# One layer mixing windowed attention, pooling and a state-space scan, plus FFN

A Trainium2 kernel in Tile, and a series of changes to it. Each change is traced through the code, then its result is given.

The kernel runs one layer over 512 tokens of width 1024: it normalises the input, computes a pooling branch, three attention groups and a chunked state-space branch, merges them through sigmoid gates, and ends with a gated feed-forward block and a last normalisation by `final_g`. Products with the weights are three float32r matmuls over high and low parts; each weight job is fetched into `wraw` and split into `wspl`, both with two slots per tag. The main loop prepares coming jobs, then runs a job body, and bodies call `step()`, which resumes every iterator in `running` and starts one from `waiting`. `manual_schedule` keeps TensorE, ScalarE, VectorE and GpSimd in written order, while waits between engines follow from tile accesses. Most intermediates share the 55 slots of tag "t", and the decay tiles `als` share three slots of tag "al".

## The inputs

The reference program's inputs, by name, type and shape:

~~~text
x: float32 [1, 512, 1024]
rel_bias: float32 [32, 18]
ln1_g: float32 [1, 1024]
w_in: float32 [1, 1024, 10128]
b_gate: float32 [1, 3072]
w_a: float32 [1, 384, 1024]
pool_w: float32 [1, 4, 256, 256]
pool_scale: float32 [1, 1024]
w_b: float32 [1, 1024, 1024]
ssd_conv_w: float32 [1, 4, 1536]
ssd_conv_b: float32 [1, 1536]
ssd_dt_bias: float32 [1, 16]
ssd_a_log: float32 [1, 16]
ssd_d: float32 [1, 16]
ssd_norm_w: float32 [1, 1024]
w_c: float32 [1, 1024, 1024]
w_o: float32 [1, 1024, 1024]
ln2_g: float32 [1, 1024]
ffn_w_up: float32 [1, 1024, 5632]
ffn_conv_w: float32 [1, 3, 5632]
ffn_conv_b: float32 [1, 5632]
ffn_w_down: float32 [1, 2816, 1024]
final_g: float32 [1024]
~~~

## The kernel

This version passes the check below.

~~~python
import math
from contextlib import ExitStack
import numpy as np
import concourse.bass as bass
import concourse.tile as tile
from concourse import mybir
from concourse._compat import with_exitstack
F32 = mybir.dt.float32
F32R = mybir.dt.float32r
AF = mybir.ActivationFunctionType
OP = mybir.AluOpType
AX = mybir.AxisListType
P = 128
S = 512
D = 1024
KD = D // P
EPS = 1e-6
HEADS = 6
DH = 64
AW = 1152
GROUPS = ((128, 1), (512, 4), (2048, 16))
BUCKETS = 32
MAXDIST = 2048
NEG = -1e30
SH = 16
DFF = 2816
KF = DFF // P
C_Q, C_K, C_V = 0, AW, 2 * AW
C_POOL = 3 * AW
C_Z = C_POOL + D
C_XBC = C_Z + D
C_DT = C_XBC + 1536
C_GATE = C_DT + SH
R_OFF = (0, 384, 640)
R_LEN = (384, 256, 256)
R_ALL = 896
STEPS = (1, 1, 4)
def _bucket(dist):
    half = BUCKETS // 2
    if dist < half:
        return dist
    large = half + int(math.log(dist / half) / math.log(MAXDIST / half) * (BUCKETS - half))
    return min(large, BUCKETS - 1)
def _constants():
    eye = np.eye(P, dtype=np.float32)
    flip = np.ascontiguousarray(eye[::-1])
    tri = np.triu(np.ones((P, P), np.float32))
    hot = np.zeros((BUCKETS + 1, R_ALL), np.float32)
    for (window, dil), off, n, zero, step in zip(GROUPS, R_OFF, R_LEN, (255, 127, 127), STEPS):
        for j in range(n):
            rel = (zero - j) // step
            if (zero - j) % step == 0 and 0 <= rel <= window // dil:
                hot[_bucket(rel * dil), off + j] = 1.0
            else:
                hot[BUCKETS, off + j] = NEG
    ramp = np.ones((4, 16), np.float32)
    for g in range(4):
        w = 2 << g
        for t in range(w):
            ramp[g, t] = w / (t + 1.0)
    return {"c_eye": eye, "c_flip": flip, "c_tri": tri, "c_hot": hot, "c_ramp": ramp}
class Job:
    def __init__(self, parts, k, c, body):
        self.parts, self.k, self.c, self.body = parts, k, c, body
        self.raw = self.split = None
        self.late = False
@with_exitstack
def trunk(ctx: ExitStack, tc, out, x, rel_bias, ln1_g, w_in, b_gate, w_a, pool_w, pool_scale, w_b,
          ssd_conv_w, ssd_conv_b, ssd_dt_bias, ssd_a_log, ssd_d, ssd_norm_w, w_c, w_o, ln2_g,
          ffn_w_up, ffn_conv_w, ffn_conv_b, ffn_w_down, final_g, c_eye, c_flip, c_tri, c_hot, c_ramp):
    nc = tc.nc
    act, dve, pool, pe, sp = nc.scalar, nc.vector, nc.gpsimd, nc.tensor, nc.sync
    x, w_in, w_a, w_b, w_c, w_o = x[0], w_in[0], w_a[0], w_b[0], w_c[0], w_o[0]
    w_up, w_down = ffn_w_up[0], ffn_w_down[0]
    out = out[0]
    cpool = ctx.enter_context(tc.tile_pool(name="const", bufs=1))
    rows = ctx.enter_context(tc.tile_pool(name="rows", bufs=1))
    wraw = ctx.enter_context(tc.tile_pool(name="wraw", bufs=2))
    wspl = ctx.enter_context(tc.tile_pool(name="wspl", bufs=2))
    upool = ctx.enter_context(tc.tile_pool(name="upool", bufs=1))
    big = ctx.enter_context(tc.tile_pool(name="big", bufs=NBIG))
    alp = ctx.enter_context(tc.tile_pool(name="alp", bufs=3))
    tiny = ctx.enter_context(tc.tile_pool(name="tiny", bufs=8))
    psum = ctx.enter_context(tc.tile_pool(name="psum", bufs=4, space=bass.MemoryType.PSUM))
    dram = ctx.enter_context(tc.tile_pool(name="dram", bufs=1, space=bass.MemoryType.DRAM))
    if ORDERED:
        ctx.enter_context(tc.manual_schedule(engines=ORDERED))
    def T(name, dt=F32, shape=(P, S)):
        return big.tile(list(shape), dt, name=name, tag="t")
    def A(name):
        return alp.tile([P, S], F32, name=name, tag="al")
    def MM(name):
        return psum.tile([P, S], F32, name=name, tag="mm")
    def SM(name):
        return psum.tile([P, S], F32, name=name, tag="sm")
    def small(name, shape, dt=F32):
        return tiny.tile(list(shape), dt, name=name, tag="tiny")
    eye = cpool.tile([P, P], F32, name="eye")
    tri = cpool.tile([P, P], F32, name="tri")
    ones = cpool.tile([P, P], F32, name="ones")
    waiting, running = [], []
    def step():
        for it in list(running):
            try:
                next(it)
            except StopIteration:
                running.remove(it)
        if waiting:
            it = waiting.pop(0)
            running.append(it)
            try:
                next(it)
            except StopIteration:
                running.remove(it)
    def after(n, it):
        for _ in range(n):
            yield
        yield from it
    def finish():
        while waiting or running:
            step()
    def fetch(job, cuts=1):
        raw = job.raw = wraw.tile([P, job.k, job.c], F32, name="raw", tag="raw")
        at = 0
        for src in job.parts:
            n = src.shape[-1] // cuts
            for i in range(cuts):
                sp.dma_start(raw[:, :, at:at + n], src[:, :, i * n:(i + 1) * n])
                at += n
    def split(job, cuts=1):
        k, c = job.k, job.c
        h = wspl.tile([P, k, c], F32R, name="wh", tag="wh")
        l = wspl.tile([P, k, c], F32R, name="wl", tag="wl")
        w = c // cuts
        for i in range(cuts):
            o = slice(i * w, (i + 1) * w)
            act.copy(h[:, :, o], job.raw[:, :, o])
            dve.tensor_sub(l[:, :, o], job.raw[:, :, o], h[:, :, o].bitcast(F32))
        job.split = h, l
    def wsrc(w, k0, k1, c0, c1):
        return w[k0 * P:k1 * P, c0:c1].rearrange("(k p) c -> p k c", p=P)
    def mm3(ps, wh, wl, xh, xl, ks, first=True, last=True, flip=False):
        n, total = 0, 3 * len(ks)
        for a, b in ((wh, xh), (wh, xl), (wl, xh)):
            for k in ks:
                l, r = (b(k), a(k)) if flip else (a(k), b(k))
                pe.matmul(ps, l, r, start=first and n == 0, stop=last and n == total - 1)
                n += 1
    def chunk_a(ps, ws, j, xh, xl, ks, lo=0, hi=S, k0=0):
        wh, wl = ws
        mm3(ps[:, lo:hi], lambda k: wh[:, k0 + k, j * P:(j + 1) * P],
            lambda k: wl[:, k0 + k, j * P:(j + 1) * P],
            lambda k: xh(k)[:, lo:hi], lambda k: xl(k)[:, lo:hi], ks)
    def jobs_a(w, c0, count, xh, xl, nk, evac, width=256):
        per = width // P
        for i in range(0, count, per):
            def body(ws, i=i):
                for j in range(per):
                    ps = MM("pa")
                    chunk_a(ps, ws, j, xh, xl, range(nk))
                    evac(i + j, ps)
                    if nk > 4 or j % 2:
                        step()
            yield Job([wsrc(w, 0, nk, c0 + i * P, c0 + i * P + width)], nk, width, body)
    def jobs_b(parts_of, c, xh, xl, nk, evac, kstep=4, mk=None, blocks=range(4), tail=0):
        acc = {}
        starts = list(range(0, nk, kstep))
        held = []
        def use(k0, k1, ws, tb):
            wh, wl = ws
            mm3(acc[tb][:, :c], lambda k: wh[:, k - k0, :], lambda k: wl[:, k - k0, :],
                lambda k: xh(k, tb), lambda k: xl(k, tb), range(k0, k1),
                k0 == 0, k1 == nk, flip=True)
        for n, k0 in enumerate(starts):
            k1 = min(nk, k0 + kstep)
            def body(ws, n=n, k0=k0, k1=k1):
                if n == 0:
                    for tb in blocks:
                        acc[tb] = (mk or MM)("pb")
                late = n >= len(starts) - tail
                if late:
                    held.append((k0, k1, ws))
                if late and n < len(starts) - 1:
                    return
                for tb in blocks:
                    for a in (held if late else [(k0, k1, ws)]):
                        use(*a, tb)
                    if k1 == nk:
                        evac(tb, acc[tb])
                    if tb % 2:
                        step()
            yield Job(parts_of(k0, k1), k1 - k0, c, body)
    def rstd_of(ss, cols, n):
        sq, v, r, t, r2 = (small(nme, [P, cols]) for nme in ("sq", "v", "r", "rt", "r2"))
        dve.tensor_scalar(v, ss, 1.0 / n, EPS, OP.mult, OP.add)
        act.activation(sq, v, AF.Sqrt)
        dve.reciprocal(r, sq)
        if cols == 1:
            dve.scalar_tensor_tensor(t, r, v, r, OP.mult, OP.mult)
        else:
            dve.tensor_mul(t, r, r)
            dve.tensor_mul(t, t, v)
        dve.tensor_scalar(t, t, -0.5, 1.5, OP.mult, OP.add)
        dve.tensor_mul(r2, t, r)
        return r2
    def squares(eng, src, ss):
        junk = T("junk")
        if eng is act:
            act.activation(junk, src, AF.Square, accum_out=ss)
        else:
            dve.scalar_tensor_tensor(junk, src, 1.0, src, OP.mult, OP.mult, accum_out=ss)
    def grow(src):
        g = rows.tile([P, D], F32, name="grow", tag="grow")
        sp.dma_start(g, src.partition_broadcast(P))
        return g
    def norm_squares(halves, g):
        ss, xg = small("ss", [P, 2]), T("xg")
        squares(act, halves[0], ss[:, 0:1])
        squares(dve, halves[1], ss[:, 1:2])
        pool.tensor_tensor(xg, halves[1], g[:, S:], OP.mult)
        return ss, xg
    def norm_apply(halves, g, xg, r):
        us = [T("u0"), T("u1")]
        dve.scalar_tensor_tensor(us[0], halves[0], r, g[:, :S], OP.mult, OP.mult)
        act.mul(us[1], xg, r)
        return us
    def norm_turn(us, uh, ul, tb):
        for h in range(2):
            ps = SM("uT")
            for j in range(4):
                pe.transpose(ps[:, j * P:(j + 1) * P], us[h][:, j * P:(j + 1) * P], eye)
            pv = ps.rearrange("p (j t) -> p j t", j=4)
            hh = uh[:, 4 * h:4 * h + 4, tb * P:(tb + 1) * P]
            act.copy(hh, pv)
            dve.tensor_sub(ul[:, 4 * h:4 * h + 4, tb * P:(tb + 1) * P], pv, hh.bitcast(F32))
    def norm_item(halves, g, uh, ul, tb):
        ss, xg = norm_squares(halves, g)
        s1 = small("s1", [P, 1])
        dve.tensor_tensor(s1, ss[:, 0:1], ss[:, 1:2], OP.add)
        us = norm_apply(halves, g, xg, rstd_of(s1, 1, D))
        yield
        norm_turn(us, uh, ul, tb)
    uh = upool.tile([P, KD, S], F32R, name="uh", tag="uh")
    ul = upool.tile([P, KD, S], F32R, name="ul", tag="ul")
    def uhk(k):
        return uh[:, k, :]
    def ulk(k):
        return ul[:, k, :]
    def columns(specs, name):
        total = sum(n for _, n in specs)
        r = T(name + "r")
        c = cpool.tile([P, total], F32, name=name)
        at, offs = 0, []
        for src, n in specs:
            sp.dma_start(r[at:at + n, :P], src)
            offs.append(at)
            at += n
        def turn():
            ps = SM(name + "p")
            pe.transpose(ps[:, :total], r[:total, :P], eye[:total, :total])
            dve.tensor_copy(c, ps[:, :total])
        return c, offs, turn
    bias = []
    def bias_rows():
        relb = T("relb")
        hot = [T(f"hot{i}") for i in range(2)]
        rv = [T(f"rv{i}") for i in range(2)]
        fl = T("flip")
        rd = dram.tile([HEADS, R_ALL], F32, name="rdram")
        dve.memset(relb[:, :18], 1.0)
        sp.dma_start(relb[:BUCKETS, :18], rel_bias)
        sp.dma_start(hot[0][:BUCKETS + 1, :S], c_hot[:, :S])
        sp.dma_start(hot[1][:BUCKETS + 1, :R_ALL - S], c_hot[:, S:])
        sp.dma_start(fl[:, :P], c_flip)
        yield
        yield
        def part(tiles, lo, n):
            i = lo // S
            return tiles[i][:, lo - i * S:lo - i * S + n]
        ps_r = [SM("psr0"), SM("psr1")]
        for g, (off, n) in enumerate(zip(R_OFF, R_LEN)):
            lo = off
            while lo < off + n:
                m = min(off + n, (lo // S + 1) * S) - lo
                pe.matmul(part(ps_r, lo, m)[:HEADS], relb[:BUCKETS + 1, 6 * g:6 * g + 6],
                          part(hot, lo, m)[:BUCKETS + 1], start=True, stop=True)
                lo += m
        for i in range(2):
            m = (S, R_ALL - S)[i]
            dve.tensor_copy(rv[i][:HEADS, :m], ps_r[i][:HEADS, :m])
            sp.dma_start(rd[:, i * S:i * S + m], rv[i][:HEADS, :m])
        for i in range(6):
            b = T(f"b{i}")
            spans = ((0, 256, 0),) if i < 3 else ((1, P, 0), (2, P, 256))
            for g, width, at in spans:
                src = bass.AP(tensor=rd.tensor, offset=rd.offset + R_OFF[g] + 2 * (i % 3) * R_ALL,
                              ap=[[1, P], [R_ALL, 2], [1, width]])
                sp.dma_start(b[:, at:at + 2 * width].rearrange("p (h c) -> p h c", h=2), src)
            bias.append(b)
        yield
        yield
        for b in bias:
            ps = SM("pbias")
            pe.matmul(ps, fl[:, :P], b, start=True, stop=True)
            dve.tensor_copy(b, ps)
            yield
    def bias_of(g, h):
        if g == 0:
            return bias[h // 2][:, (h % 2) * 256:(h % 2) * 256 + 256]
        o = 256 * (g - 1) + (h % 2) * P
        return bias[3 + h // 2][:, o:o + P]
    def perm(ap, g):
        return ap if g == 0 else ap.rearrange("p (j r) -> p r j", r=4)
    def grouped(ap, g):
        return ap if g == 0 else ap.rearrange("p (r j) -> p r j", r=4)
    def vstat(u, k, g, b):
        return u[:, k, b * P:(b + 1) * P] if g == 0 else u[:, k, b:S:4]
    dtr = cpool.tile([P, 4, SH], F32, name="dtr")
    V, QK, OT, NM, LS = {}, {}, {}, {}, {}
    def v_jobs(g):
        extra = SH if g == 0 else 0
        def parts(k0, k1):
            c = C_V + 384 * g
            r = [wsrc(w_in, k0, k1, c, c + 384)]
            if extra:
                r.append(wsrc(w_in, k0, k1, C_DT, C_DT + SH))
            return r
        def evac(tb, ps):
            t = T(f"v{g}")
            (act.copy if tb % 2 else dve.tensor_copy)(t[:, :384], ps[:, :384])
            if extra:
                dve.tensor_copy(dtr[:, tb, :], ps[:, 384:400])
            V[g, tb] = t
        return jobs_b(parts, 384 + extra, lambda k, tb: vstat(uh, k, g, tb),
                      lambda k, tb: vstat(ul, k, g, tb), KD, evac)
    def qk_jobs(g):
        for i in range(3):
            def body(ws, i=i):
                for j, which in enumerate("qk"):
                    ps = MM("pqk")
                    chunk_a(ps, ws, j, uhk, ulk, range(KD))
                    t = T(f"{which}{g}")
                    if which == "q":
                        act.mul(grouped(t, g), perm(ps, g), 0.125)
                    else:
                        dve.tensor_copy(grouped(t, g), perm(ps, g))
                    QK[which, g, i] = t
                    step()
            cq, ck = C_Q + 384 * g + i * P, C_K + 384 * g + i * P
            yield Job([wsrc(w_in, 0, KD, cq, cq + P), wsrc(w_in, 0, KD, ck, ck + P)], KD, 256, body)
    def attend(g):
        nm = cpool.tile([P, 4, HEADS], F32, name=f"nm{g}")
        ls = cpool.tile([P, 4, HEADS], F32, name=f"ls{g}")
        if g == 0:
            banks = [[(1, 0, 2), (2, 1, 2)], [(3, 2, 2), (0, 0, 1)]]
        else:
            banks = [[(n, n, 1) for n in range(4)]]
        outs = {}
        def item(h, nb, bank):
            c, pb = h // 2, DH * (h % 2)
            q, k = QK["q", g, c], QK["k", g, c]
            b = bias_of(g, h)
            ps = SM("ps")
            off, spans = 0, []
            for n, kb, w in bank:
                pe.matmul(ps[:, off:off + w * P], q[pb:pb + DH, n * P:(n + 1) * P],
                          k[pb:pb + DH, kb * P:(kb + w) * P], start=True, stop=True)
                spans.append((n, kb, w, off))
                off += w * P
            total = off
            sb = T("sb")
            if g == 0 and total == 384:
                dve.tensor_tensor(sb[:, :256], ps[:, :256], b, OP.add)
                dve.tensor_tensor(sb[:, 256:384], ps[:, 256:384], b[:, P:], OP.add)
                for n, kb, w, off in spans:
                    dve.tensor_reduce(nm[:, n, h:h + 1], sb[:, off:off + w * P],
                                      AX.X, OP.max, negate=True)
            else:
                n = len(bank)
                dve.tensor_tensor(sb.rearrange("p (n c) -> p n c", n=n),
                                  ps.rearrange("p (n c) -> p n c", n=n),
                                  b.unsqueeze(1).to_broadcast([P, n, S // n]), OP.add)
                n0 = bank[0][0]
                dve.tensor_reduce(nm[:, n0:n0 + n, h], sb.rearrange("p (n c) -> p n c", n=n),
                                  AX.X, OP.max, negate=True)
            for n, kb, w, off in spans:
                act.activation(sb[:, off:off + w * P], sb[:, off:off + w * P], AF.Exp,
                               bias=nm[:, n, h:h + 1], accum_out=ls[:, n, h:h + 1])
            yield
            yield
            pt = SM("pt")
            for o in range(0, total, P):
                pe.transpose(pt[:, o:o + P], sb[:, o:o + P], eye)
            (act.copy if h % 2 else dve.tensor_copy)(sb[:, :total], pt[:, :total])
            yield
            if c not in outs:
                outs[c] = SM("po")
            po = outs[c]
            for n, kb, w, off in spans:
                for i in range(w):
                    pe.matmul(po[pb:pb + DH, n * P:(n + 1) * P],
                              V[g, kb + i][:, h * DH:(h + 1) * DH],
                              sb[:, off + i * P:off + (i + 1) * P], start=i == 0, stop=i == w - 1)
            if h % 2 and nb == len(banks) - 1:
                o = T(f"o{g}")
                (act.copy if c % 2 else dve.tensor_copy)(perm(o, g), grouped(po, g))
                OT[g, c] = o
        def stats():
            for src, store, nme in ((nm, NM, "nmT"), (ls, LS, "lsT")):
                ps = SM("pst")
                for n in range(4):
                    pe.transpose(ps[:HEADS, n * P:(n + 1) * P], src[:, n, :], eye)
                t = T(nme)
                dve.tensor_copy(perm(t[:HEADS], g), grouped(ps[:HEADS], g))
                store[g] = t
            return
            yield
        for h in range(HEADS):
            for nb, bank in enumerate(banks):
                waiting.append(item(h, nb, bank))
        waiting.append(stats())
    AO = []
    def combine():
        mm, den, tmp = T("mmin"), T("den"), T("dtmp")
        yield
        dve.tensor_tensor(mm[:HEADS], NM[0][:HEADS], NM[1][:HEADS], OP.min)
        dve.tensor_tensor(mm[:HEADS], mm[:HEADS], NM[2][:HEADS], OP.min)
        for g in range(3):
            n = NM[g][:HEADS]
            dve.tensor_tensor(n, mm[:HEADS], n, OP.subtract)
            act.activation(n, n, AF.Exp)
        yield
        for g in range(3):
            n, l = NM[g][:HEADS], LS[g][:HEADS]
            dve.tensor_tensor(tmp[:HEADS] if g else den[:HEADS], n, l, OP.mult)
            if g:
                dve.tensor_tensor(den[:HEADS], den[:HEADS], tmp[:HEADS], OP.add)
        yield
        dve.reciprocal(tmp[:HEADS], den[:HEADS])
        wd = dram.tile([3, HEADS, S], F32, name="wd")
        for g in range(3):
            n = NM[g][:HEADS]
            pool.tensor_tensor(n, n, tmp[:HEADS], OP.mult)
            sp.dma_start(wd[g], n)
        yield
        for c in range(3):
            for g in range(3):
                wb = T("wb")
                for hh in range(2):
                    sp.dma_start(wb[DH * hh:DH * hh + DH, :],
                                 wd[g, 2 * c + hh, :].partition_broadcast(DH))
                pool.tensor_tensor(OT[g, c], OT[g, c], wb, OP.mult)
            yield
            if c:
                split_o(c - 1)
        yield
        split_o(2)
    def split_o(c):
        for g in (1, 2):
            dve.tensor_tensor(OT[0, c], OT[0, c], OT[g, c], OP.add)
        ah, al = T("ah", F32R), T("al", F32R)
        act.copy(ah, OT[0, c])
        dve.tensor_sub(al, OT[0, c], ah.bitcast(F32))
        AO.append((ah, al))
    ramp = cpool.tile([P, 4, 16], F32, name="ramp")
    DP, YB = {}, {}
    def pool_evac(m, ps):
        g = m // 2
        w = 2 << g
        u = T("pu")
        act.copy(u, ps)
        cur, sh = u, 1
        while sh < w:
            nxt = T("psw")
            pool.tensor_tensor(nxt[:, sh:], cur[:, sh:], cur[:, :S - sh], OP.add)
            pool.tensor_copy(nxt[:, :sh], cur[:, :sh])
            cur, sh = nxt, sh * 2
        pool.tensor_tensor(cur[:, :w], cur[:, :w], ramp[:, g, :w], OP.mult)
        def later():
            yield
            d = T("pd")
            dve.scalar_tensor_tensor(d, cur, 1.0 / w, u, OP.mult, OP.subtract)
            dh, dl = T("pdh", F32R), T("pdl", F32R)
            act.copy(dh, d)
            dve.tensor_sub(dl, d, dh.bitcast(F32))
            DP[m] = (dh, dl)
        running.append(later())
    def pool_out_job():
        def body(ws):
            for m in range(8):
                g, j = m // 2, m % 2
                ps = MM("ppw")
                chunk_a(ps, ws, j, lambda k: DP[2 * g + k][0], lambda k: DP[2 * g + k][1], range(2),
                        k0=2 * g)
                yh, yl = T("ybh", F32R), T("ybl", F32R)
                sc = col[:, o_ps + m:o_ps + m + 1]
                act.mul(yh, ps, sc)
                dve.scalar_tensor_tensor(yl, ps, sc, yh.bitcast(F32), OP.mult, OP.subtract)
                YB[m] = (yh, yl)
                if m % 4 == 3:
                    step()
        yield Job([pool_w[0].rearrange("g (k p) d -> p (g k) d", p=P)], 8, 256, body)
    XS, YT, Y = {}, {}, {}
    def xbc_evac(m, ps):
        t = T("xcv")
        act.activation(t, ps, AF.Identity, bias=col[:, o_cb + m:o_cb + m + 1],
                       scale=col[:, o_cw + 36 + m:o_cw + 36 + m + 1])
        for k in range(3):
            sh = 3 - k
            dve.scalar_tensor_tensor(t[:, sh:], ps[:, :S - sh],
                                     col[:, o_cw + 12 * k + m:o_cw + 12 * k + m + 1],
                                     t[:, sh:], OP.mult, OP.add)
        XS[m] = t
    n16 = 4 * SH
    cst = {}
    def ssd_prep():
        f = lambda nme: cst.setdefault(nme, cpool.tile([P, n16], F32, name=nme))
        b16 = cst["b16"] = cpool.tile([P, 3, SH], F32, name="b16")
        for i, src in enumerate((ssd_dt_bias, ssd_a_log, ssd_d)):
            sp.dma_start(b16[:, i, :], src[0].partition_broadcast(P))
        yield
        v4 = lambda t: t.rearrange("p (a b) -> p a b", a=4)
        bc = lambda i: b16[:, i, :].unsqueeze(1).to_broadcast([P, 4, SH])
        xx, t, u, s, zz, dtv, a = (f(nme) for nme in ("dtx", "dtt", "dtu", "dts", "dtz", "dtv", "dta"))
        dve.tensor_tensor(v4(xx), dtr, bc(0), OP.add)
        dve.scalar_tensor_tensor(t, xx, -1.0, xx, OP.mult, OP.max)
        act.activation(t, t, AF.Exp, scale=-1.0)
        act.activation(b16[:, 1, :], b16[:, 1, :], AF.Exp)
        yield
        dve.tensor_scalar(u, t, 2.0, None, OP.add)
        dve.reciprocal(u, u)
        dve.tensor_mul(s, t, u)
        dve.tensor_mul(zz, s, s)
        dve.tensor_scalar(u, zz, 2.0 / 17, 2.0 / 15, OP.mult, OP.add)
        for d in (13, 11, 9, 7, 5, 3, 1):
            dve.tensor_mul(u, u, zz)
            dve.tensor_scalar(u, u, 2.0 / d, None, OP.add)
        dve.tensor_mul(u, u, s)
        dve.scalar_tensor_tensor(dtv, xx, 0.0, u, OP.max, OP.add)
        dve.scalar_tensor_tensor(v4(a), v4(dtv), -1.0, bc(1), OP.mult, OP.mult)
        yield
        yield
        ps = SM("pcs")
        pe.matmul(ps[:, :n16], tri, a, start=True, stop=True)
        pe.matmul(ps[:, n16:2 * n16], ones, a, start=True, stop=True)
        acs, tot, dec, ea = (f(nme) for nme in ("acs", "tot", "dec", "ea"))
        dve.tensor_copy(acs, ps[:, :n16])
        dve.tensor_copy(tot, ps[:, n16:2 * n16])
        dve.tensor_tensor(dec, tot, acs, OP.subtract)
        act.activation(dec, dec, AF.Exp)
        act.activation(tot, tot, AF.Exp)
        act.activation(ea, acs, AF.Exp)
        yield
        pt = SM("pact")
        for c in range(4):
            pe.transpose(pt[:SH, c * P:(c + 1) * P], acs[:, c * SH:(c + 1) * SH], eye)
        at = T("acst")
        dve.tensor_copy(at[:SH], pt[:SH])
        ad = cst["ad"] = dram.tile([SH, S], F32, name="ad")
        sp.dma_start(ad, at[:SH])
    def hb(t, c, h0, n=8):
        return t[:, c * SH + h0:c * SH + h0 + n].unsqueeze(2).to_broadcast([P, n, DH])
    def h3(t):
        return t.rearrange("p (h d) -> p h d", h=8)
    btok, prev, done = {}, {}, set()
    def btok_item(gi):
        ps = SM("pbt")
        for c in range(4):
            pe.transpose(ps[:, c * P:(c + 1) * P], XS[8 + gi][:, c * P:(c + 1) * P], eye)
        t = btok[gi] = T("btok")
        act.copy(t, ps)
        return
        yield
    def ssd_item(c, gi):
        cs = slice(c * P, (c + 1) * P)
        dtv, acs, dec, tot, ea, b16, ad = (cst[n] for n in ("dtv", "acs", "dec", "tot", "ea", "b16", "ad"))
        als = []
        for q in range(2):
            al = A("al")
            h0 = 8 * gi + 4 * q
            sp.dma_start(al.rearrange("p (h l) -> p h l", h=4), ad[h0:h0 + 4, cs].partition_broadcast(P))
            als.append(al)
        ps = SM("pxs")
        for j in range(4):
            pe.transpose(ps[:, j * P:(j + 1) * P], XS[4 * gi + j][:, cs], eye)
        xc, y = T("xc"), T("y")
        dve.tensor_tensor(h3(xc), h3(ps), hb(dtv, c, 8 * gi), OP.mult)
        dve.tensor_tensor(h3(y), h3(ps), b16[:, 2, 8 * gi:8 * gi + 8].unsqueeze(2)
                          .to_broadcast([P, 8, DH]), OP.mult)
        Y[c, gi] = y
        pcb = SM("pcb")
        pe.matmul(pcb[:, :P], XS[8 + gi][:, cs], XS[10 + gi][:, cs], start=True, stop=True)
        cbt = T("cbt", F32, (P, P))
        dve.tensor_tensor(cbt, pcb[:, :P], tri, OP.mult)
        if c < 3:
            xd = T("xd")
            pool.tensor_tensor(h3(xd), h3(xc), hb(dec, c, 8 * gi), OP.mult)
        yield
        for q in range(2):
            a3 = als[q].rearrange("p (h l) -> p h l", h=4)
            for j in range(4):
                i = c * SH + 8 * gi + 4 * q + j
                dve.tensor_scalar(a3[:, j, :], a3[:, j, :], acs[:, i:i + 1], 0.0, OP.subtract, OP.min)
            act.activation(als[q], als[q], AF.Exp)
            dve.tensor_tensor(a3, a3, cbt.unsqueeze(1).to_broadcast([P, 4, P]), OP.mult)
        if c and c < 3:
            nw = T("st")
            pool.tensor_tensor(h3(nw), h3(prev[gi]), hb(tot, c, 8 * gi), OP.mult)
        yield
        yield
        py = SM("py")
        for q in range(2):
            for j in range(4):
                o = (4 * q + j) * DH
                pe.matmul(py[:, o:o + DH], als[q][:, j * P:(j + 1) * P], xc[:, o:o + DH],
                          start=True, stop=True)
        if c:
            po = SM("pyo")
            pe.matmul(po, XS[10 + gi][:, cs], prev[gi], start=True, stop=True)
            t = T("yo")
            dve.tensor_tensor(h3(t), h3(po), hb(ea, c, 8 * gi), OP.mult)
        dve.tensor_tensor(y, y, py, OP.add)
        if c:
            pool.tensor_tensor(y, y, t, OP.add)
        if c < 3:
            pst = SM("pst")
            pe.matmul(pst, btok[gi][:, cs], xd, start=True, stop=True)
            if c == 0:
                nw = T("st")
                act.copy(nw, pst)
            else:
                dve.tensor_tensor(nw, nw, pst, OP.add)
            prev[gi] = nw
        done.add((c, gi))
    def ssd_start():
        for m in (8, 9, 0, 1, 2, 3, 10, 4, 5, 6, 7, 11):
            act.activation(XS[m], XS[m], AF.Silu)
        for gi in range(2):
            waiting.append(btok_item(gi))
        for c in range(4):
            for gi in range(2):
                waiting.append(ssd_item(c, gi))
                waiting.append(iter(()))
    ssg = cpool.tile([P, 8], F32, name="ssg")
    def z_jobs(gi):
        def evac(tb, ps):
            t = T("zs")
            act.activation(t, ps, AF.Silu)
            assert (tb, gi) in done
            y = Y[tb, gi]
            dve.tensor_tensor(y, y, t, OP.mult)
            squares(act, y, ssg[:, 4 * gi + tb:4 * gi + tb + 1])
        return jobs_b(lambda k0, k1: [wsrc(w_in, k0, k1, C_Z + S * gi, C_Z + S * gi + S)], S,
                      lambda k, tb: uh[:, k, tb * P:(tb + 1) * P],
                      lambda k, tb: ul[:, k, tb * P:(tb + 1) * P], KD, evac)
    def y_norm(gi):
        g = cst["norm_w"]
        r = rstd_of(ssg[:, 4 * gi:4 * gi + 4], 4, S)
        for tb in range(4):
            y = Y[tb, gi]
            dve.scalar_tensor_tensor(y, y, r[:, tb:tb + 1], g[:, gi * S:(gi + 1) * S],
                                     OP.mult, OP.mult)
        yield
        for j in range(4):
            ps = SM("pyt")
            for tb in range(4):
                pe.transpose(ps[:, tb * P:(tb + 1) * P], Y[tb, gi][:, j * P:(j + 1) * P], eye)
            yh, yl = T("yth", F32R), T("ytl", F32R)
            act.copy(yh, ps)
            dve.tensor_sub(yl, ps, yh.bitcast(F32))
            YT[4 * gi + j] = (yh, yl)
            if j % 2:
                yield
    MG, MH, SG = {}, {}, {}
    def gate_jobs(b, lo=0, hi=8):
        def evac(m, ps):
            s = SG[b, lo + m] = T("sg")
            o = o_bg + 8 * b + lo + m
            act.activation(s, ps, AF.Sigmoid, bias=col[:, o:o + 1])
        return jobs_a(w_in, C_GATE + b * D + lo * P, hi - lo, uhk, ulk, KD, evac)
    def branch_jobs(b, w, parts, nk, last=False):
        def evac(m, ps):
            s = SG[b, m]
            dve.tensor_tensor(s, s, ps, OP.mult)
            if m not in MG:
                MG[m] = s
                return
            (dve if last else pool).tensor_tensor(MG[m], MG[m], s, OP.add)
            if last:
                h, l = T("mgh", F32R), T("mgl", F32R)
                act.copy(h, MG[m])
                dve.tensor_sub(l, MG[m], h.bitcast(F32))
                MH[m] = (h, l)
        return jobs_a(w, 0, 8, lambda k: parts[k][0], lambda k: parts[k][1], nk, evac,
                      width=256 if nk > 4 else 512)
    X1 = {}
    nxt = {}
    late = []
    def load_x1():
        nxt["g2"] = grow(ln2_g[0])
        for tb in range(4):
            for h in range(2):
                t = X1[tb, h] = T("x1")
                sp.dma_start(t, x[tb * P:(tb + 1) * P, h * S:(h + 1) * S])
    def wo_jobs(pair, h):
        def evac(tb, ps):
            t = X1[tb, h]
            dve.tensor_tensor(t, t, ps, OP.add)
            if h:
                if "uh" not in nxt:
                    nxt["uh"] = upool.tile([P, KD, S], F32R, name="uh2", tag="uh")
                    nxt["ul"] = upool.tile([P, KD, S], F32R, name="ul2", tag="ul")
                it = norm_item([X1[tb, 0], X1[tb, 1]], nxt["g2"], nxt["uh"], nxt["ul"], tb)
                next(it)
                (late if pair else running).append(it if pair else after(1, it))
        return jobs_b(lambda k0, k1: [wsrc(w_o, k0, k1, h * S, h * S + S)], S,
                      lambda k, tb: MH[k][0][:, tb * P:(tb + 1) * P],
                      lambda k, tb: MH[k][1][:, tb * P:(tb + 1) * P], KD, evac,
                      blocks=(2 * pair, 2 * pair + 1))
    ACTS = {}
    ff = {}
    def ff_cols():
        ff["c0"], (ff["w0"],), t0 = columns([
            (ffn_conv_w[0].rearrange("k (c p) -> (k c) p", p=P)[0:128], 128)], "fcol0")
        ff["c1"], (ff["w1"], ff["b"]), t1 = columns([
            (ffn_conv_w[0].rearrange("k (c p) -> (k c) p", p=P)[128:132], 4),
            (ffn_conv_b[0].rearrange("(c p) -> c p", p=P), 44)], "fcol1")
        def turn():
            yield
            yield
            t0()
            t1()
        running.append(turn())
    def fw(k, m):
        i = 44 * k + m
        return ff["c0"][:, i:i + 1] if i < 128 else ff["c1"][:, i - 128:i - 127]
    HC = {}
    def up_evac(m, ps):
        t = HC[m] = T("hc")
        act.activation(t, ps, AF.Identity, bias=ff["c1"][:, ff["b"] + m:ff["b"] + m + 1], scale=fw(2, m))
        for k in range(2):
            sh = 2 - k
            dve.scalar_tensor_tensor(t[:, sh:], ps[:, :S - sh], fw(k, m), t[:, sh:], OP.mult, OP.add)
        if m < KF:
            act.activation(t, t, AF.Silu)
            return
        a = HC[m - KF]
        pool.tensor_tensor(a, a, t, OP.mult)
        def later():
            yield
            h, l = T("fh", F32R), T("fl", F32R)
            act.copy(h, a)
            dve.tensor_sub(l, a, h.bitcast(F32))
            ACTS[m - KF] = (h, l)
        running.append(later())
    def up_jobs():
        held = []
        for p in range(KF // 2):
            for half in range(2):
                def body(ws, p=p, half=half):
                    uh2, ul2 = nxt["uh"], nxt["ul"]
                    xh, xl = (lambda k: uh2[:, k, :]), (lambda k: ul2[:, k, :])
                    if p == 0:
                        for j in range(2):
                            ps = MM("pu")
                            chunk_a(ps, ws, j, xh, xl, range(KD), 0, 256)
                            held.append((ws, j, ps, KF * half + j))
                            if len(held) in (2, 3):
                                next(late.pop(0), None)
                        if half == 0:
                            return
                        for n, (ws_, j, ps, m) in enumerate(held):
                            chunk_a(ps, ws_, j, xh, xl, range(KD), 256, S)
                            if n == 1:
                                ff["late"].prepare()
                            up_evac(m, ps)
                            step()
                        return
                    for j in range(2):
                        ps = MM("pu")
                        chunk_a(ps, ws, j, xh, xl, range(KD))
                        up_evac(KF * half + 2 * p + j, ps)
                        step()
                c = half * DFF + p * 256
                job = Job([wsrc(w_up, 0, KD, c, c + 256)], KD, 256, body)
                if p == 0 and half:
                    job.late, ff["late"] = True, job
                yield job
    fin = {}
    def down_jobs(h):
        def evac(tb, ps):
            gf = fin["g"]
            t = X1[tb, h]
            dve.tensor_tensor(t, t, ps, OP.add)
            if h == 0:
                ss = fin[tb] = cpool.tile([P, 2], F32, name=f"fss{tb}")
                squares(act, t, ss[:, 0:1])
                pool.tensor_tensor(t, t, gf[:, :S], OP.mult)
                return
            ss = fin[tb]
            squares(act, t, ss[:, 1:2])
            s1 = small("s1", [P, 1])
            dve.tensor_tensor(s1, ss[:, 0:1], ss[:, 1:2], OP.add)
            r = rstd_of(s1, 1, D)
            dve.scalar_tensor_tensor(t, t, r, gf[:, S:], OP.mult, OP.mult)
            act.mul(X1[tb, 0], X1[tb, 0], r)
            for i in (1, 0):
                sp.dma_start(out[tb * P:(tb + 1) * P, i * S:(i + 1) * S], X1[tb, i])
        return jobs_b(lambda k0, k1: [wsrc(w_down, k0, k1, h * S, h * S + S)], S,
                      lambda k, tb: ACTS[k][0][:, tb * P:(tb + 1) * P],
                      lambda k, tb: ACTS[k][1][:, tb * P:(tb + 1) * P], KF, evac,
                      mk=(MM, SM)[h], tail=2 if h else 0)
    class Call:
        def __init__(self, fn):
            self.fn = fn
    def program():
        yield from jobs_a(w_in, C_POOL, 8, uhk, ulk, KD, pool_evac)
        yield Call(lambda: waiting.append(bias_rows()))
        yield from gate_jobs(1)
        yield from pool_out_job()
        yield from branch_jobs(1, w_b, YB, 8)
        for g in range(3):
            yield from v_jobs(g)
            yield from qk_jobs(g)
            yield Call(lambda g=g: attend(g))
            if g == 0:
                yield Call(lambda: waiting.insert(0, ssd_prep()))
        yield Call(lambda: waiting.append(combine()))
        yield from jobs_a(w_in, C_XBC, 12, uhk, ulk, KD, xbc_evac)
        yield Call(ssd_start)
        yield from gate_jobs(0)
        yield Call(lambda: cst.setdefault("norm_w", grow(ssd_norm_w[0])))
        yield from gate_jobs(2, 0, 4)
        yield from branch_jobs(0, w_a, AO, 3)
        yield from z_jobs(0)
        yield from z_jobs(1)
        yield Call(lambda: waiting.extend([y_norm(0), y_norm(1)]))
        yield from gate_jobs(2, 4, 8)
        yield Call(finish)
        yield from branch_jobs(2, w_c, YT, 8, last=True)
        yield Call(load_x1)
        for pair in range(2):
            for h in range(2):
                yield from wo_jobs(pair, h)
            if pair == 0:
                yield Call(ff_cols)
        yield from up_jobs()
        yield Call(lambda: fin.setdefault("g", grow(final_g)))
        yield Call(finish)
        yield from down_jobs(0)
        yield from down_jobs(1)
    jobs = list(program())
    weights = [j for j in jobs if isinstance(j, Job)]
    xin, warm = {}, small("warm", [P, 1])
    dve.memset(ones, 1.0)
    dve.memset(warm, 1.0)
    act.activation(warm, warm, AF.Sqrt)
    wm = SM("wm")
    for i in range(WARM):
        pe.matmul(wm[:, :P], ones, ones, start=True, stop=True)
    def load_x(tb):
        for h in range(2):
            t = xin[tb, h] = T("xin")
            sp.dma_start(t, x[tb * P:(tb + 1) * P, h * S:(h + 1) * S])
    load_x(0)
    load_x(1)
    g1 = grow(ln1_g[0])
    sp.dma_start(eye, c_eye)
    fetch(weights[0], 2)
    fetch(weights[1])
    load_x(2)
    load_x(3)
    sp.dma_start(ramp, c_ramp.partition_broadcast(P))
    col, (o_cw, o_cb, o_bg, o_ps), turn = columns([
        (ssd_conv_w[0].rearrange("k (c p) -> (k c) p", p=P), 48),
        (ssd_conv_b[0].rearrange("(c p) -> c p", p=P), 12),
        (b_gate[0].rearrange("(c p) -> c p", p=P), 24),
        (pool_scale[0].rearrange("(c p) -> c p", p=P), 8)], "col")
    sp.dma_start(tri, c_tri)
    def norm_pair(tb):
        pairs = [[xin[t, 0], xin[t, 1]] for t in (tb, tb + 1)]
        sq = [norm_squares(p, g1) for p in pairs]
        s2 = small("s2", [P, 2])
        for i in range(2):
            dve.tensor_tensor(s2[:, i:i + 1], sq[i][0][:, 0:1], sq[i][0][:, 1:2], OP.add)
        r = rstd_of(s2, 2, D)
        us = [norm_apply(pairs[i], g1, sq[i][1], r[:, i:i + 1]) for i in range(2)]
        return lambda: [norm_turn(us[i], uh, ul, tb + i) for i in range(2)]
    first = [MM("pa") for _ in range(4)]
    def begin(n, lo, hi):
        wh, wl = weights[n].split
        for a, b, i in ((wh, uh, 0), (wh, ul, 1), (wl, uh, 2)):
            for j in range(2):
                for k in range(KD):
                    pe.matmul(first[2 * n + j][:, lo:hi], a[:, k, j * P:(j + 1) * P], b[:, k, lo:hi],
                              start=i + k == 0, stop=i == 2 and k == KD - 1)
        if hi == S:
            for j in range(2):
                pool_evac(2 * n + j, first[2 * n + j])
                step()
    norm_pair(0)()
    split(weights[0], 2)
    begin(0, 0, 256)
    split(weights[1], 2)
    go = norm_pair(2)
    begin(1, 0, 256)
    go()
    turn()
    fetch(weights[2])
    fetch(weights[3])
    begin(0, 256, S)
    split(weights[2])
    begin(1, 256, S)
    n = 0
    for job in jobs:
        if not isinstance(job, Job):
            job.fn()
            continue
        if n >= 2:
            def prepare(n=n):
                if n + 1 < len(weights) and weights[n + 1].split is None:
                    split(weights[n + 1])
                for m in (n + 2, n + 3):
                    if m < len(weights) and weights[m].raw is None:
                        fetch(weights[m])
            if job.late:
                job.prepare = prepare
            else:
                prepare()
            job.body(job.split)
        n += 1
    finish()
from concourse.engine_type import EngineType
ORDERED = {EngineType.PE, EngineType.Activation, EngineType.DVE, EngineType.Pool}
NBIG = 55
WARM = 24
_INS = ['x', 'rel_bias', 'ln1_g', 'w_in', 'b_gate', 'w_a', 'pool_w', 'pool_scale', 'w_b',
        'ssd_conv_w', 'ssd_conv_b', 'ssd_dt_bias', 'ssd_a_log', 'ssd_d', 'ssd_norm_w', 'w_c',
        'w_o', 'ln2_g', 'ffn_w_up', 'ffn_conv_w', 'ffn_conv_b', 'ffn_w_down', 'final_g']
def kernel(**inputs):
    import concourse.bacc as _bacc
    from concourse.bass_utils import run_bass_kernel_spmd as _run
    nc = _bacc.Bacc("TRN2", target_bir_lowering=False, num_devices=1, dynamic_dma_scratch_size=1024)
    arrays, args = {}, {}
    def put(name, a):
        a = np.ascontiguousarray(a)
        arrays[f"in_{name}_dram"] = a
        args[name] = nc.dram_tensor(f"in_{name}_dram", a.shape, mybir.dt.from_np(a.dtype),
                                    kind="ExternalInput").ap()
    for name in _INS:
        put(name, inputs[name])
    for name, a in _constants().items():
        put(name, a)
    o = nc.dram_tensor("out_0_dram", (1, S, D), F32, kind="ExternalOutput").ap()
    with tile.TileContext(nc) as tc:
        trunk(tc, o, **args)
    r = _run(nc, [arrays], core_ids=[0])
    return r.results[0]["out_0_dram"]
~~~

## The check

Each version is built for the chip and then run in the instruction-level simulator with its race detector on. The run must end, and the outputs must be finite and agree with the reference within bounds. A version can fail by a data race (a PSUM bank conflict among them), a semaphore race, a deadlock, NaN or inf, wrong values, a read of memory that it has not written, or a refusal by the build. The simulator fills memory that was never written with NaN and refuses most reads of bytes that still belong to an earlier tile. Tile gives a tile its slot at its first write; tiles of one tag take their slots in the order in which the code first writes them, while other ready work may be reordered; a deadlock over slots is found when the kernel is built.

## Change 1, to the kernel above

~~~diff
--- before.py
+++ after.py
@@ -562,7 +562,7 @@
         return t[:, c * SH + h0:c * SH + h0 + n].unsqueeze(2).to_broadcast([P, n, DH])
     def h3(t):
         return t.rearrange("p (h d) -> p h d", h=8)
-    btok, prev, done = {}, {}, set()
+    btok, prev = {}, {}
     def btok_item(gi):
         ps = SM("pbt")
         for c in range(4):
@@ -631,9 +631,8 @@
             else:
                 dve.tensor_tensor(nw, nw, pst, OP.add)
             prev[gi] = nw
-        done.add((c, gi))
     def ssd_start():
-        for m in (8, 9, 0, 1, 2, 3, 10, 4, 5, 6, 7, 11):
+        for m in range(12):
             act.activation(XS[m], XS[m], AF.Silu)
         for gi in range(2):
             waiting.append(btok_item(gi))
@@ -646,7 +645,6 @@
         def evac(tb, ps):
             t = T("zs")
             act.activation(t, ps, AF.Silu)
-            assert (tb, gi) in done
             y = Y[tb, gi]
             dve.tensor_tensor(y, y, t, OP.mult)
             squares(act, y, ssg[:, 4 * gi + tb:4 * gi + tb + 1])
@@ -712,7 +710,7 @@
                     nxt["ul"] = upool.tile([P, KD, S], F32R, name="ul2", tag="ul")
                 it = norm_item([X1[tb, 0], X1[tb, 1]], nxt["g2"], nxt["uh"], nxt["ul"], tb)
                 next(it)
-                (late if pair else running).append(it if pair else after(1, it))
+                (late if pair else running).append(it)
         return jobs_b(lambda k0, k1: [wsrc(w_o, k0, k1, h * S, h * S + S)], S,
                       lambda k, tb: MH[k][0][:, tb * P:(tb + 1) * P],
                       lambda k, tb: MH[k][1][:, tb * P:(tb + 1) * P], KD, evac,
@@ -829,9 +827,9 @@
         yield from jobs_a(w_in, C_XBC, 12, uhk, ulk, KD, xbc_evac)
         yield Call(ssd_start)
         yield from gate_jobs(0)
+        yield from branch_jobs(0, w_a, AO, 3)
         yield Call(lambda: cst.setdefault("norm_w", grow(ssd_norm_w[0])))
         yield from gate_jobs(2, 0, 4)
-        yield from branch_jobs(0, w_a, AO, 3)
         yield from z_jobs(0)
         yield from z_jobs(1)
         yield Call(lambda: waiting.extend([y_norm(0), y_norm(1)]))
~~~

The change drops the `done` set and its assert, runs the `Silu` calls in index order, resumes the first pair's `norm_item` one step earlier, and moves `branch_jobs(0, w_a, AO, 3)` ahead of `gate_jobs(2, 0, 4)`. Two things are to be checked: whether `AO` holds all three pairs when `branch_jobs` reads it, and whether each `ssd_item` has completed `Y[tb, gi]` before `z_jobs` multiplies it.

After `attend(0)` and `waiting.insert(0, ssd_prep())`, `waiting` holds 14 iterators. Each `step()` removes one, and `v_jobs` plus `qk_jobs` make ten steps per group, so 14 - 10 + 7 - 10 + 7 + 1 leaves nine, with `combine` last. The twelve `C_XBC` steps start it on the ninth and resume it three times. In `gate_jobs(0)`, steps 3, 4 and 5 run `split_o(0)`, `split_o(1)` and `split_o(2)`. That job list makes eight steps, so `AO` has three pairs before `branch_jobs` indexes it.

`ssd_start` queues 18 iterators; `ssd_item(3, 0)` is the 15th and `ssd_item(3, 1)` the 17th. Three yields put an item's last part three steps after its start, at steps 18 and 20.

Eight gate, four branch and four gate steps precede `z_jobs(0)`, whose first body makes steps 17 and 18. Its second body multiplies `Y[0, 0]` to `Y[3, 0]` after step 18, and `z_jobs(1)` multiplies after step 22. Every addition into `Y` is written ahead of its multiply, and tile accesses keep that order. The earlier `norm_turn` only makes TensorE wait for `us`, whose inputs come from matmuls written before it, and the `Silu` calls touch separate tiles and all precede the items.

Verdict: it passes the check.

Result: the version passed the check.

## Change 2, to the kernel above

~~~diff
--- before.py
+++ after.py
@@ -445,11 +445,13 @@
         yield
         for c in range(3):
             for g in range(3):
-                wb = T("wb")
+                wb = A("wb")
                 for hh in range(2):
                     sp.dma_start(wb[DH * hh:DH * hh + DH, :],
                                  wd[g, 2 * c + hh, :].partition_broadcast(DH))
                 pool.tensor_tensor(OT[g, c], OT[g, c], wb, OP.mult)
+            for g in (1, 2):
+                pool.tensor_tensor(OT[0, c], OT[0, c], OT[g, c], OP.add)
             yield
             if c:
                 split_o(c - 1)
~~~

The change takes `wb` from the three-slot "al" tag instead of "t" and adds two Pool additions into `OT[0, c]` inside `combine`, leaving `split_o` as it was. Two things are to be checked: whether `OT[0, c]` receives `OT[1, c]` and `OT[2, c]` exactly once before `act.copy` reads it, and whether `wb` and the `als` tiles can share the "al" slots without a circular wait.

In `combine`, the products `OT[0, c]`, `OT[1, c]` and `OT[2, c]` are scaled on Pool, and the new loop then adds `OT[1, c]` and `OT[2, c]` into `OT[0, c]`. After the yields, `split_o(c)` still runs `dve.tensor_tensor(OT[0, c], OT[0, c], OT[g, c], OP.add)` for `g` 1 and 2. Neither `OT[1, c]` nor `OT[2, c]` is rewritten between the two loops. So `act.copy(ah, OT[0, c])` reads group 0 once and groups 1 and 2 twice.

The nine `wb` tiles are each read by one Pool multiply directly behind their DMAs. At the third `gate_jobs(0)` step `combine` sits in `running` and issues its last three `wb` before `waiting` yields the first `ssd_item`. All `als` therefore queue behind multiplies that need no `als`, and three slots close no circle.

The defect is the doubled sum. The group weights share one denominator `den`, so groups 1 and 2 enter with twice their share for every token and head pair. `AO` carries this into `branch_jobs(0, w_a, AO, 3)` and into the output.

Verdict: it gives wrong values.

Result: the version gave wrong values.

~~~text
output 0 (1, 512, 1024): relative error 2.881e-01 (under 2e-2 is asked for); farthest at (0, 4, 223): 23.93385887145996 for -12.610451698303223
~~~

## Change 3, on top of change 1

~~~diff
--- before.py
+++ after.py
@@ -112,10 +112,6 @@
                 next(it)
             except StopIteration:
                 running.remove(it)
-    def after(n, it):
-        for _ in range(n):
-            yield
-        yield from it
     def finish():
         while waiting or running:
             step()
@@ -159,8 +155,7 @@
                     ps = MM("pa")
                     chunk_a(ps, ws, j, xh, xl, range(nk))
                     evac(i + j, ps)
-                    if nk > 4 or j % 2:
-                        step()
+                    step()
             yield Job([wsrc(w, 0, nk, c0 + i * P, c0 + i * P + width)], nk, width, body)
     def jobs_b(parts_of, c, xh, xl, nk, evac, kstep=4, mk=None, blocks=range(4), tail=0):
         acc = {}
@@ -368,7 +363,7 @@
                 spans.append((n, kb, w, off))
                 off += w * P
             total = off
-            sb = T("sb")
+            sb, pr = T("sb"), T("pr")
             if g == 0 and total == 384:
                 dve.tensor_tensor(sb[:, :256], ps[:, :256], b, OP.add)
                 dve.tensor_tensor(sb[:, 256:384], ps[:, 256:384], b[:, P:], OP.add)
@@ -423,6 +418,7 @@
     def combine():
         mm, den, tmp = T("mmin"), T("den"), T("dtmp")
         yield
+        pool.tensor_tensor
         dve.tensor_tensor(mm[:HEADS], NM[0][:HEADS], NM[1][:HEADS], OP.min)
         dve.tensor_tensor(mm[:HEADS], mm[:HEADS], NM[2][:HEADS], OP.min)
         for g in range(3):
@@ -445,19 +441,19 @@
         yield
         for c in range(3):
             for g in range(3):
-                wb = T("wb")
+                wb = A("wb")
                 for hh in range(2):
                     sp.dma_start(wb[DH * hh:DH * hh + DH, :],
                                  wd[g, 2 * c + hh, :].partition_broadcast(DH))
                 pool.tensor_tensor(OT[g, c], OT[g, c], wb, OP.mult)
+            for g in (1, 2):
+                pool.tensor_tensor(OT[0, c], OT[0, c], OT[g, c], OP.add)
             yield
             if c:
                 split_o(c - 1)
         yield
         split_o(2)
     def split_o(c):
-        for g in (1, 2):
-            dve.tensor_tensor(OT[0, c], OT[0, c], OT[g, c], OP.add)
         ah, al = T("ah", F32R), T("al", F32R)
         act.copy(ah, OT[0, c])
         dve.tensor_sub(al, OT[0, c], ah.bitcast(F32))
~~~

The change removes `after`, steps after every `jobs_a` chunk, allocates an unused tile `pr`, takes `wb` from the "al" tag, and moves the `OT` additions from `split_o` to Pool in `combine`. Two things are to be checked: whether `pr`, never written, takes no "t" slot and is read by nothing, and whether `wb` and `als` can share three "al" slots without a circular wait.

The line `sb, pr = T("sb"), T("pr")` only names a second tile. A tile takes its slot at its first write; the later lines of `item` write and read `sb`, and none names `pr`. The 55 "t" slots serve the same written tiles as without it.

The nine `wb` tiles are written in `combine` at steps 1, 2 and 3 of `gate_jobs(0)`, three per step. `ssd_item(0, 0)` starts in step 3, and `step()` resumes `running` before it pops `waiting`, so all `wb` precede all `als`. Each `wb` has one reader, the Pool multiply, which needs no `als`; the slots pass on without a circle. Between items, `py` at step t + 3 is issued before the next item's second part in that step, so the freeing matmuls come first.

Pool adds `OT[1, c]` and `OT[2, c]` once, and `split_o` now holds no addition. The extra steps affect only the `nk` = 3 branch: eight steps instead of four, all after `split_o(2)` at gate step 5. All `ssd_item` parts end by step 20, before `z_jobs(0)` begins.

Verdict: it passes the check.

Result: the version passed the check.

## Change 4, to the kernel above

~~~diff
--- before.py
+++ after.py
@@ -423,6 +423,7 @@
     def combine():
         mm, den, tmp = T("mmin"), T("den"), T("dtmp")
         yield
+        pool.tensor_tensor
         dve.tensor_tensor(mm[:HEADS], NM[0][:HEADS], NM[1][:HEADS], OP.min)
         dve.tensor_tensor(mm[:HEADS], mm[:HEADS], NM[2][:HEADS], OP.min)
         for g in range(3):
@@ -445,19 +446,19 @@
         yield
         for c in range(3):
             for g in range(3):
-                wb = T("wb")
+                wb = A("wb")
                 for hh in range(2):
                     sp.dma_start(wb[DH * hh:DH * hh + DH, :],
                                  wd[g, 2 * c + hh, :].partition_broadcast(DH))
                 pool.tensor_tensor(OT[g, c], OT[g, c], wb, OP.mult)
+            for g in (1, 2):
+                pool.tensor_tensor(OT[0, c], OT[0, c], OT[g, c], OP.add)
             yield
             if c:
                 split_o(c - 1)
         yield
         split_o(2)
     def split_o(c):
-        for g in (1, 2):
-            dve.tensor_tensor(OT[0, c], OT[0, c], OT[g, c], OP.add)
         ah, al = T("ah", F32R), T("al", F32R)
         act.copy(ah, OT[0, c])
         dve.tensor_sub(al, OT[0, c], ah.bitcast(F32))
~~~

The change takes `wb` from the three-slot "al" tag, moves the additions into `OT[0, c]` from Vector in `split_o` to Pool in `combine`, and adds a bare `pool.tensor_tensor` expression. Two things are to be checked: whether `wb` and the `als` tiles of `ssd_item` can share the "al" slots without a circular wait, and whether `OT[0, c]` holds all three groups once before `split_o` copies it.

Tag "al" has three slots. `combine` writes three `wb` tiles at each of steps 1, 2 and 3 of `gate_jobs(0)`. `ssd_start` queues two `btok_item` iterators first, so `ssd_item(0, 0)` is popped in step 3, after `step()` has resumed `combine` in `running`. All nine `wb` are thus first written before any `als`. The only reader of a `wb` is the Pool multiply behind its DMAs, which reads `OT` and `wb` alone, and no Pool instruction reads `als`. The `als` wait for those multiplies, and the multiplies never wait for `als`, so no circle closes. Among items, an older `py` at step t + 3 is issued ahead of the next item's second part.

For each `c`, Pool scales `OT[0, c]`, `OT[1, c]` and `OT[2, c]`, then adds the last two into the first, in written order. `split_o(c)` runs two yields later and holds no addition any more. Its `act.copy(ah, OT[0, c])` depends on the last Pool write and reads each group once. The bare `pool.tensor_tensor` looks up a method without calling it and issues nothing.

Verdict: it passes the check.

Result: the version passed the check.

## Change 5, on top of change 1

~~~diff
--- before.py
+++ after.py
@@ -393,6 +393,7 @@
                 pe.transpose(pt[:, o:o + P], sb[:, o:o + P], eye)
             (act.copy if h % 2 else dve.tensor_copy)(sb[:, :total], pt[:, :total])
             yield
+            yield
             if c not in outs:
                 outs[c] = SM("po")
             po = outs[c]
@@ -608,6 +609,7 @@
             pool.tensor_tensor(h3(nw), h3(prev[gi]), hb(tot, c, 8 * gi), OP.mult)
         yield
         yield
+        yield
         py = SM("py")
         for q in range(2):
             for j in range(4):
@@ -634,6 +636,7 @@
     def ssd_start():
         for m in range(12):
             act.activation(XS[m], XS[m], AF.Silu)
+        waiting.append(iter(()))
         for gi in range(2):
             waiting.append(btok_item(gi))
         for c in range(4):
@@ -710,7 +713,7 @@
                     nxt["ul"] = upool.tile([P, KD, S], F32R, name="ul2", tag="ul")
                 it = norm_item([X1[tb, 0], X1[tb, 1]], nxt["g2"], nxt["uh"], nxt["ul"], tb)
                 next(it)
-                (late if pair else running).append(it)
+                (late if pair else running).append(it if pair else after(1, it))
         return jobs_b(lambda k0, k1: [wsrc(w_o, k0, k1, h * S, h * S + S)], S,
                       lambda k, tb: MH[k][0][:, tb * P:(tb + 1) * P],
                       lambda k, tb: MH[k][1][:, tb * P:(tb + 1) * P], KD, evac,
@@ -827,9 +830,9 @@
         yield from jobs_a(w_in, C_XBC, 12, uhk, ulk, KD, xbc_evac)
         yield Call(ssd_start)
         yield from gate_jobs(0)
-        yield from branch_jobs(0, w_a, AO, 3)
         yield Call(lambda: cst.setdefault("norm_w", grow(ssd_norm_w[0])))
         yield from gate_jobs(2, 0, 4)
+        yield from branch_jobs(0, w_a, AO, 3)
         yield from z_jobs(0)
         yield from z_jobs(1)
         yield Call(lambda: waiting.extend([y_norm(0), y_norm(1)]))
~~~

The change adds a yield to `item` and to `ssd_item`, queues an empty iterator in `ssd_start`, restores `after(1, it)`, and moves `branch_jobs(0, w_a, AO, 3)` back behind `gate_jobs(2, 0, 4)`. Two things are to be checked: whether the "al" slots held by `als` are released without a circular wait, and whether every `ssd_item` has added `py` to `Y[tb, gi]` before `z_jobs` multiplies it.

An `ssd_item` started at step t writes two `als`; the next one, at t + 2, takes the third slot and waits for one that `py` at t + 4 frees. Its `dve.tensor_scalar` at t + 3 therefore stalls VectorE until TensorE reaches `py`. In between lie only main-job matmuls whose weights were split earlier and whose PSUM slots earlier lines freed. TensorE gets there, and no circle closes.

`waiting` is empty when `ssd_start` runs, because the twelve `C_XBC` steps took its nine iterators. It now receives an empty iterator, two `btok_item`, then items alternating with empties. `ssd_item(3, 0)` is the 16th. Eight gate, four gate and four branch steps precede `z_jobs(0)`, so the item starts at the last of them, step 16, and four yields put its last part at step 20.

The first `z_jobs(0)` body makes steps 17 and 18. The second evacuates `tb` 0 and 1, makes step 19, evacuates 2 and 3, then makes step 20. So `Y[3, 0]` is multiplied by `t` and squared into `ssg` before `py` is added. Rows 384 to 511 carry an ungated, wrongly normalised term.

Verdict: it gives wrong values.

Result: the version gave wrong values.

~~~text
output 0 (1, 512, 1024): relative error 3.592e-01 (under 2e-2 is asked for); farthest at (0, 425, 657): -46.536460876464844 for 48.292076110839844
~~~

## Change 6, on top of change 3

~~~diff
--- before.py
+++ after.py
@@ -63,7 +63,6 @@
     def __init__(self, parts, k, c, body):
         self.parts, self.k, self.c, self.body = parts, k, c, body
         self.raw = self.split = None
-        self.late = False
 @with_exitstack
 def trunk(ctx: ExitStack, tc, out, x, rel_bias, ln1_g, w_in, b_gate, w_a, pool_w, pool_scale, w_b,
           ssd_conv_w, ssd_conv_b, ssd_dt_bias, ssd_a_log, ssd_d, ssd_norm_w, w_c, w_o, ln2_g,
@@ -363,7 +362,7 @@
                 spans.append((n, kb, w, off))
                 off += w * P
             total = off
-            sb, pr = T("sb"), T("pr")
+            sb = T("sb")
             if g == 0 and total == 384:
                 dve.tensor_tensor(sb[:, :256], ps[:, :256], b, OP.add)
                 dve.tensor_tensor(sb[:, 256:384], ps[:, 256:384], b[:, P:], OP.add)
@@ -763,10 +762,8 @@
                                 next(late.pop(0), None)
                         if half == 0:
                             return
-                        for n, (ws_, j, ps, m) in enumerate(held):
+                        for ws_, j, ps, m in held:
                             chunk_a(ps, ws_, j, xh, xl, range(KD), 256, S)
-                            if n == 1:
-                                ff["late"].prepare()
                             up_evac(m, ps)
                             step()
                         return
@@ -776,10 +773,7 @@
                         up_evac(KF * half + 2 * p + j, ps)
                         step()
                 c = half * DFF + p * 256
-                job = Job([wsrc(w_up, 0, KD, c, c + 256)], KD, 256, body)
-                if p == 0 and half:
-                    job.late, ff["late"] = True, job
-                yield job
+                yield Job([wsrc(w_up, 0, KD, c, c + 256)], KD, 256, body)
     fin = {}
     def down_jobs(h):
         def evac(tb, ps):
@@ -911,16 +905,12 @@
             job.fn()
             continue
         if n >= 2:
-            def prepare(n=n):
-                if n + 1 < len(weights) and weights[n + 1].split is None:
-                    split(weights[n + 1])
-                for m in (n + 2, n + 3):
-                    if m < len(weights) and weights[m].raw is None:
-                        fetch(weights[m])
-            if job.late:
-                job.prepare = prepare
-            else:
-                prepare()
+            if n + 1 < len(weights) and weights[n + 1].split is None:
+                split(weights[n + 1])
+            if n + 2 < len(weights) and weights[n + 2].raw is None:
+                fetch(weights[n + 2])
+            if n + 3 < len(weights) and weights[n + 3].raw is None:
+                fetch(weights[n + 3])
             job.body(job.split)
         n += 1
     finish()
~~~

The change removes the unused `pr` tile and the deferred `prepare`, so every job's next split and fetches are issued before its body. Two things are to be checked: whether the split issued before the second `up_jobs` body can get `wspl` slots while `held` chunks still need the first body's weights, and whether the `late` norm items write columns 256 to 512 of `nxt["uh"]` before those chunks read them.

Tag `wh` of `wspl` has two slots. Before the second `up_jobs` body they hold the weights of the first and second up jobs. The first job's tile is last read by the `held` chunks over columns 256 to `S`, which the second body issues. The main loop now calls `split(weights[n + 1])` for the third job ahead of `job.body(job.split)`, so its `act.copy` waits for the first job's slot.

One `late` item is resumed in the first body and fills columns 256 to 384. The other is resumed in the second body, when `held` has three entries; its `act.copy(hh, pv)` fills columns 384 to 512. `manual_schedule` keeps ScalarE in written order, so this copy stands behind the split's copy.

The circle is: the third `wh` needs a slot; that needs the `held` matmuls; those need columns 384 to 512; those need `act.copy(hh, pv)`, which is behind the third `wh`. The two `raw` slots hold the third and fourth jobs, so the fifth fetch waits for the same split.

Verdict: it deadlocks.

Result: the version deadlocked.

~~~text
DeadlockException: Deadlock detected!
Tile wh_5495 (needed by I-5497, InstTensorCopy from kernel.py::132) is waiting for a slot of tag 'wh' (without tag= or offset=, a tile's tag is its name) of pool 'wspl' (bufs=2); all of that tag's slots are held by wh_5345, wh_5425.
Tile raw_5499 (needed by I-5500, InstDMACopy from kernel.py::123) is waiting for a slot of tag 'raw' (without tag= or offset=, a tile's tag is its name) of pool 'wraw' (bufs=2); all of that tag's slots are held by raw_5349, raw_5429.
If the tiles on a line above must be live at the same time, raise bufs= for their tag or give some of them another tag.
  line 939, in kernel: with tile.TileContext(nc) as tc:
~~~

## Change 7, on top of change 3

~~~diff
--- before.py
+++ after.py
@@ -63,7 +63,6 @@
     def __init__(self, parts, k, c, body):
         self.parts, self.k, self.c, self.body = parts, k, c, body
         self.raw = self.split = None
-        self.late = False
 @with_exitstack
 def trunk(ctx: ExitStack, tc, out, x, rel_bias, ln1_g, w_in, b_gate, w_a, pool_w, pool_scale, w_b,
           ssd_conv_w, ssd_conv_b, ssd_dt_bias, ssd_a_log, ssd_d, ssd_norm_w, w_c, w_o, ln2_g,
@@ -379,14 +378,15 @@
                 dve.tensor_reduce(nm[:, n0:n0 + n, h], sb.rearrange("p (n c) -> p n c", n=n),
                                   AX.X, OP.max, negate=True)
             for n, kb, w, off in spans:
-                act.activation(sb[:, off:off + w * P], sb[:, off:off + w * P], AF.Exp,
+                act.activation(pr[:, off:off + w * P], sb[:, off:off + w * P], AF.Exp,
                                bias=nm[:, n, h:h + 1], accum_out=ls[:, n, h:h + 1])
             yield
             yield
             pt = SM("pt")
             for o in range(0, total, P):
-                pe.transpose(pt[:, o:o + P], sb[:, o:o + P], eye)
-            (act.copy if h % 2 else dve.tensor_copy)(sb[:, :total], pt[:, :total])
+                pe.transpose(pt[:, o:o + P], pr[:, o:o + P], eye)
+            prt = T("prt")
+            (act.copy if h % 2 else dve.tensor_copy)(prt[:, :total], pt[:, :total])
             yield
             if c not in outs:
                 outs[c] = SM("po")
@@ -395,7 +395,7 @@
                 for i in range(w):
                     pe.matmul(po[pb:pb + DH, n * P:(n + 1) * P],
                               V[g, kb + i][:, h * DH:(h + 1) * DH],
-                              sb[:, off + i * P:off + (i + 1) * P], start=i == 0, stop=i == w - 1)
+                              prt[:, off + i * P:off + (i + 1) * P], start=i == 0, stop=i == w - 1)
             if h % 2 and nb == len(banks) - 1:
                 o = T(f"o{g}")
                 (act.copy if c % 2 else dve.tensor_copy)(perm(o, g), grouped(po, g))
@@ -763,10 +763,8 @@
                                 next(late.pop(0), None)
                         if half == 0:
                             return
-                        for n, (ws_, j, ps, m) in enumerate(held):
+                        for ws_, j, ps, m in held:
                             chunk_a(ps, ws_, j, xh, xl, range(KD), 256, S)
-                            if n == 1:
-                                ff["late"].prepare()
                             up_evac(m, ps)
                             step()
                         return
@@ -776,10 +774,7 @@
                         up_evac(KF * half + 2 * p + j, ps)
                         step()
                 c = half * DFF + p * 256
-                job = Job([wsrc(w_up, 0, KD, c, c + 256)], KD, 256, body)
-                if p == 0 and half:
-                    job.late, ff["late"] = True, job
-                yield job
+                yield Job([wsrc(w_up, 0, KD, c, c + 256)], KD, 256, body)
     fin = {}
     def down_jobs(h):
         def evac(tb, ps):
@@ -911,16 +906,12 @@
             job.fn()
             continue
         if n >= 2:
-            def prepare(n=n):
-                if n + 1 < len(weights) and weights[n + 1].split is None:
-                    split(weights[n + 1])
-                for m in (n + 2, n + 3):
-                    if m < len(weights) and weights[m].raw is None:
-                        fetch(weights[m])
-            if job.late:
-                job.prepare = prepare
-            else:
-                prepare()
+            if n + 1 < len(weights) and weights[n + 1].split is None:
+                split(weights[n + 1])
+            if n + 2 < len(weights) and weights[n + 2].raw is None:
+                fetch(weights[n + 2])
+            if n + 3 < len(weights) and weights[n + 3].raw is None:
+                fetch(weights[n + 3])
             job.body(job.split)
         n += 1
     finish()
~~~

The change writes the exponentials to `pr` and their transposes to a new tile `prt` instead of reusing `sb`, and issues every job's split and fetches before its body. Two things are to be checked: whether the "t" slots suffice for the added tiles without a circular wait, and whether the split before the second `up_jobs` body can get `wspl` slots while `held` chunks still need the first body's weights.

An `item` now writes `sb` and `pr` in its first part and `prt` two steps later. `sb` ends with `AF.Exp`, `pr` with the transposes, `prt` with the `po` matmuls. Four items in consecutive parts hold six tiles. At the third `C_XBC` step, counted high, `MG` has 8, `bias` 6, `V` 8, `QK` 6, `OT` 6, `NM` and `LS` 4, `XS` 3: with the six, at most 47 of 55 slots.

Tag `wh` has two slots. Ahead of the second `up_jobs` body they hold the first and second jobs' weights, and `split` for the third job is now issued there. The first job's tile is still to be read by the `held` chunks over columns 256 to `S`, inside that body. Those chunks need columns 384 to 512 of `nxt["uh"]`, which the second `late` item writes by `act.copy(hh, pv)`, also inside that body.

ScalarE runs in written order. Its split copy waits for a `wh` slot, the slot waits for the `held` matmuls, the matmuls wait for `act.copy(hh, pv)`, and that copy waits behind the split. The fifth job's `raw` waits too: the third's is unread.

Verdict: it deadlocks.

Result: the version deadlocked.

~~~text
DeadlockException: Deadlock detected!
Tile wh_5543 (needed by I-5545, InstTensorCopy from kernel.py::132) is waiting for a slot of tag 'wh' (without tag= or offset=, a tile's tag is its name) of pool 'wspl' (bufs=2); all of that tag's slots are held by wh_5393, wh_5473.
Tile raw_5547 (needed by I-5548, InstDMACopy from kernel.py::123) is waiting for a slot of tag 'raw' (without tag= or offset=, a tile's tag is its name) of pool 'wraw' (bufs=2); all of that tag's slots are held by raw_5397, raw_5477.
If the tiles on a line above must be live at the same time, raise bufs= for their tag or give some of them another tag.
  line 940, in kernel: with tile.TileContext(nc) as tc:
~~~
